# A change to a kernel

A Trainium2 kernel in raw Bass. Each change is traced through the code before it is run; then its result is given, and at the end why.

## The inputs

From the reference program:

~~~python
D_MODEL = 1024
BATCH = 1
SEQ = 1024
DEPTH = 2
GRID_W = 64
CTX_LEN = 256
HEAD_DIM = 64
GROUP_HEADS = 4
GROUP_WIDTH = GROUP_HEADS * HEAD_DIM
N_MIXERS = 4
MIX_WIDTH = N_MIXERS * GROUP_WIDTH
KV_HEADS = 2
KV_GROUPS = GROUP_HEADS // KV_HEADS
KV_WIDTH = KV_HEADS * HEAD_DIM
GDN_CONV = 3
GDN_CHUNK = 64
HGRN_CHUNK = 16
Q_BLOCK = 128
WINDOW = 128
ROPE_THETA = 10000.0
D_FF = 2816
FFN_CONV = 3
N_MOD = 6
EPS = 1e-6
NEG = -1e30
F32 = jnp.float32
IN_SIZES = (
    3 * GROUP_WIDTH,
    GROUP_WIDTH,
    2 * GROUP_HEADS,
    2 * GROUP_HEADS,
    GROUP_WIDTH,
    2 * KV_WIDTH,
    GROUP_WIDTH,
    2 * KV_WIDTH,
    GROUP_WIDTH,
    2 * GROUP_WIDTH,
    GROUP_WIDTH,
    GROUP_WIDTH,
)
IN_WIDTH = sum(IN_SIZES)
kernel_name = 'hybrid_parallel_heads_dit_block'
_drawn_inputs = setup_inputs
def setup_inputs(seed: int = 0) -> dict:
    key = jax.random.key(seed)
    ks = jax.random.split(key, 25)
    def normal(k, shape, scale):
        return jax.random.normal(k, shape, F32) * scale
    def gain(k, shape):
        return 1.0 + 0.05 * jax.random.normal(k, shape, F32)
    dt = jnp.exp(jax.random.uniform(ks[14], (DEPTH, 2, GROUP_HEADS), F32, math.log(1e-3), math.log(1e-1)))
    return {
        'x': normal(ks[0], (BATCH, SEQ, D_MODEL), 1.0),
        'c': normal(ks[1], (BATCH, D_MODEL), 1.0),
        'ctx': normal(ks[2], (BATCH, CTX_LEN, D_MODEL), 1.0),
        'c_ctx': normal(ks[3], (D_MODEL,), 1.0),
        'ada_w': normal(ks[4], (DEPTH, D_MODEL, N_MOD * D_MODEL), D_MODEL ** -0.5),
        'ada_b': normal(ks[5], (DEPTH, N_MOD * D_MODEL), 0.02),
        'norm_pre_mix': gain(ks[6], (DEPTH, D_MODEL)),
        'norm_post_mix': gain(ks[7], (DEPTH, D_MODEL)),
        'norm_pre_ffn': gain(ks[8], (DEPTH, D_MODEL)),
        'norm_post_ffn': gain(ks[9], (DEPTH, D_MODEL)),
        'w_in': normal(ks[10], (DEPTH, D_MODEL, IN_WIDTH), D_MODEL ** -0.5),
        'w_out': normal(ks[11], (DEPTH, MIX_WIDTH, D_MODEL), MIX_WIDTH ** -0.5),
        'gdn_conv_w': normal(ks[12], (DEPTH, GDN_CONV, 3 * GROUP_WIDTH), GDN_CONV ** -0.5),
        'gdn_a_log': jnp.log(jax.random.uniform(ks[13], (DEPTH, 2, GROUP_HEADS), F32, 1.0, 16.0)),
        'gdn_dt_bias': dt + jnp.log(-jnp.expm1(-dt)),
        'gdn_norm': gain(ks[15], (DEPTH, HEAD_DIM)),
        'attn_q_norm': gain(ks[16], (DEPTH, HEAD_DIM)),
        'attn_k_norm': gain(ks[17], (DEPTH, HEAD_DIM)),
        'swa_sink': normal(ks[18], (DEPTH, GROUP_HEADS), 0.5),
        'hgrn_lb_raw': normal(ks[19], (DEPTH, 2, GROUP_WIDTH), 0.5),
        'hgrn_norm': gain(ks[20], (DEPTH, HEAD_DIM)),
        'ffn_w_up': normal(ks[21], (DEPTH, D_MODEL, 2 * D_FF), D_MODEL ** -0.5),
        'ffn_conv_w': normal(ks[22], (DEPTH, FFN_CONV, 2 * D_FF), FFN_CONV ** -0.5),
        'ffn_conv_b': normal(ks[23], (DEPTH, 2 * D_FF), 0.02),
        'ffn_w_down': normal(ks[24], (DEPTH, D_FF, D_MODEL), D_FF ** -0.5),
    }
def setup_inputs(seed=0):
    import zlib
    import numpy as np
    out = dict(_drawn_inputs(seed))
    spreads = {}
    factors = {'gdn_norm': 2.953,
     'attn_q_norm': 8.0,
     'attn_k_norm': 8.0,
     'swa_sink': 59.076,
     'hgrn_lb_raw': 7.213,
     'hgrn_norm': 2.904,
     'ffn_conv_b': 4.096}
    for name, (base, spread) in spreads.items():
        noise = np.random.default_rng([zlib.crc32(name.encode()), seed]).standard_normal(out[name].shape)
        drawn = base * np.exp(spread * noise) if base else spread * noise
        out[name] = jnp.asarray(drawn.astype(out[name].dtype))
    for name, factor in factors.items():
        out[name] = (out[name] * factor).astype(out[name].dtype)
    return out
~~~

## The kernel

This version passes the check below. Parts that the changes do not touch are left out, as marked.

~~~python
from contextlib import ExitStack
import numpy as np
import concourse.bass as bass
from concourse import mybir
ALU = mybir.AluOpType
ACT = mybir.ActivationFunctionType
F32 = mybir.dt.float32
F32R = mybir.dt.float32r
U32 = mybir.dt.uint32
BF16 = mybir.dt.bfloat16
AX_X = mybir.AxisListType.X
P = 128
D_MODEL = 1024
SEQ = 1024
CTX = 256
T = SEQ + CTX
DEPTH = 2
HD = 64
H = 4
KD = D_MODEL // P
NT = T // P
# ... lines 22 to 27 stand in the diff
NEG = -1e30
T_HF, T_HI, T_BK, T_BV, T_CK, T_CV, T_GK, T_GV, T_GQ, T_Z, T_BQ, T_CQ, T_HQ, T_HG, T_BETA = (
    0, 4, 6, 7, 8, 9, 10, 12, 14, 16, 18, 20, 22, 24, 26)
# ... lines 31 to 48 left out
V_SINK = V_LB + DEPTH * 4
# ... lines 50 to 59 left out
C_EYE = C_BLK + P
# ... lines 61 to 65 left out
C_BAND = C_PAIR + 2 * PAIRS * HD
# ... lines 67 to 69 left out
N_BASE = C_EYE
N_MIX = C_BAND
# ... lines 72 to 102 left out
class Chip:
    def __init__(self, nc):
        self.nc = nc
        self.count = 0
# ... lines 107 to 112 left out
    def sb(self, stack, name, shape, dt=F32, side=None):
        return stack.enter_context(self.nc.sbuf_tensor(f"{name}_{self.count}", shape, dt, side=side))
    def twin(self, stack, name, shape):
        whole = self.sb(stack, name, shape)
        offset = self.nc.sbuf_base - 4 * int(np.prod(shape[1:]))
        return whole, self.nc.alloc_sbuf_tensor_at(f"{name}_rest_{self.count}", shape, F32R, offset=offset)
    def banks(self, stack, name, n):
        return stack.enter_context(self.nc.psum_tensor(f"{name}_{self.count}", [P, n * 512], F32))
    def sem(self, stack, name):
        return stack.enter_context(self.nc.semaphore(f"{name}_{self.count}"))
    def sems(self, stack, name, n):
        return [self.sem(stack, f"{name}{i}") for i in range(n)]
    def mark(self, name):
        if name not in self.lent:
            if len(self.lent) == len(self.marks):
                self.marks.append(Mark(self.sem(self.whole, f"mark{len(self.marks)}")))
            self.lent[name] = self.marks[len(self.lent)]
        return self.lent[name]
# ... lines 131 to 140 left out
class Mark:
    def __init__(self, sem):
        self.sem, self.base = sem, 0
    def at(self, n):
        return self.base + n
def load_phase(k, a):
    with k.phase() as st:
        own_a, vecs_dve, diff_act, own_v = (k.sem(st, s) for s in ("own_a", "vecs_dve", "diff_act", "own_v"))
        vecs_in, x_in = k.sem(st, "vecs_in"), k.sem(st, "x_in")
        with k.nc.Block() as block:
            @block.sync
            def _(sp):
                sp.dma_start(k.all_vecs[:, :, :], a["vecs"]).then_inc(vecs_in, 16)
                sp.dma_start(k.consts[:, :], a["consts"][:, 0:N_BASE]).then_inc(x_in, 16)
                sp.dma_start(k.ada_b[:, :], a["ada_b"]).then_inc(x_in, 16)
                sp.dma_start(k.cond[:, :, :], a["cond_cols"]).then_inc(x_in, 16)
                for t in range(2):
                    sp.dma_start(k.xT[:, t, :], a["xT"][:, t, :]).then_inc(k.x_tiles[t].sem, 16)
                sp.wait_ge(x_in, 48)
                sp.sem_inc(x_in, -48)
            @block.scalar
            def _(act):
                act.wait_ge(vecs_in, 16)
                act.sem_inc(vecs_in, -16)
                act.sem_inc(vecs_dve, 1)
                for l in range(DEPTH):
                    act.activation(k.all_sink[:, l], k.all_vecs[:, l, V_SINK:V_SINK + H], ACT.Copy,
                                   scale=-float(HD ** 0.5))
                    act.activation(k.all_expa[:, l], k.all_vecs[:, l, V_ALOG:V_ALOG + 1], ACT.Exp).then_inc(own_a, 1)
                    act.wait_ge(own_a, 1)
                    act.sem_inc(own_a, -1)
                act.activation(k.all_expa[:, :, :], k.all_expa[:, :, :], ACT.Copy, scale=-1.0).then_inc(own_a, 1)
                act.wait_ge(own_a, 1)
                act.sem_inc(own_a, -1)
                act.wait_ge(diff_act, 1)
                act.sem_inc(diff_act, -1)
                act.activation(k.all_lb[:, 1, 4:8], k.all_lb[:, 1, 0:4], ACT.Sigmoid, scale=-1.0)
                act.activation(k.all_lb[:, 1, 0:4], k.all_lb[:, 1, 0:4], ACT.Sigmoid).then_inc(own_a, 1)
                act.wait_ge(own_a, 1)
                act.sem_inc(own_a, -1)
            @block.vector
            def _(dve):
                dve.memset(k.eps[:, :], EPS)
                dve.memset(k.all_lb[:, 0, 0:4], 0.0)
                dve.memset(k.all_lb[:, 0, 4:8], 1.0).then_inc(own_v, 1)
                dve.wait_ge(own_v, 1)
                dve.sem_inc(own_v, -1)
                dve.wait_ge(vecs_dve, 1)
                dve.sem_inc(vecs_dve, -1)
                dve.tensor_tensor(k.all_lb[:, 1, 0:4], k.all_vecs[:, 1, V_LB + 4:V_LB + 8],
                                  k.all_vecs[:, 1, V_LB:V_LB + 4], ALU.subtract).then_inc(own_v, 1)
                dve.wait_ge(own_v, 1)
                dve.sem_inc(own_v, -1)
                dve.sem_inc(diff_act, 1)
# ... lines 195 to 218 left out
def row_factor(k, act, own, out, sums, width):
    act.activation(out, sums, ACT.Ln, scale=1.0 / width, bias=k.eps[:, 0:1]).then_inc(own, 1)
    act.wait_ge(own, 1)
    act.sem_inc(own, -1)
    act.activation(out, out, ACT.Exp, scale=-0.5).then_inc(own, 1)
    act.wait_ge(own, 1)
    act.sem_inc(own, -1)
class Norm:
    def __init__(self, k, st, n, m_shift, m_scale, sq, acc, r, ps, spill=None, ada=None):
# ... lines 228 to 235 left out
        self.cond_done, self.ada_done, self.rows_done, self.turned = (
            k.mark(s) for s in ("ada_cond", "ada_done", "ada_rows", "ada_turned"))
# ... lines 238 to 253 left out
    def scalar(self, act, between):
# ... lines 255 to 259 left out
        if self.ada is None:
            act.activation(self.ps[:, 0:n], self.r[:, 0:n], ACT.Copy).then_inc(self.root_dve, 1)
# ... lines 262 to 294 left out
    def vector(self, dve, between):
# ... lines 296 to 318 left out
        if self.ada is not None:
            between(0)
            between(1)
            dve.wait_ge(self.turned.sem, self.turned.at(1))
# ... lines 323 to 332 left out
        def scale(t):
# ... lines 334 to 355 left out
    def tensor(self, pe):
# ... lines 357 to 365 left out
        if self.ada is not None:
# ... lines 367 to 371 left out
            mm.then_inc(self.turned.sem, 1)
# ... lines 373 to 393 left out
def input_projection_phase(k, a, layer):
    with k.phase() as st:
# ... lines 396 to 404 left out
        own_a, own_v, mix_in = k.sem(st, "own_a"), k.sem(st, "own_v"), k.sem(st, "mix_in")
# ... lines 406 to 416 left out
        if layer == 0:
            early = k.h[:, :, :].rearrange("p t n -> p (t n)").rearrange("p (i c) -> p i c", c=2 * D_MODEL)
            late = ada_w[:, :, :, :].rearrange("p s n c -> p s (n c)")
            extra = k.banks(st, "ada_sums", 2)
# ... lines 421 to 433 left out
        def round_weights(act, s):
            act.wait_ge(w_in[s], 16)
            act.sem_inc(w_in[s], -16)
            act.activation(w_hi[:, s], raw[:, s], ACT.Copy).then_inc(own_a, 1)
# ... lines 438 to 440 left out
        def rest_of_weights(dve, s):
            dve.wait_ge(hi_dve[s], 1)
            dve.sem_inc(hi_dve[s], -1)
            dve.tensor_tensor(w_lo[:, s], raw[:, s], w_hi[:, s].bitcast(F32), ALU.subtract).then_inc(own_v, 1)
# ... lines 445 to 486 left out
        def collect_conv(act, s, tile, n, next_item):
# ... lines 488 to 494 left out
            act.activation(out[:, s, 0:n], ps[s][:, 0:n], ACT.Copy, scale=k.vec(V_GCONV + 6 + j)).then_inc(centre_done.sem, 1)
            round_weights(act, s)
            act.wait_ge(side_done.sem, side_done.at(sum(len(conv_parts(rows_of(t))) for t in range(T_GK, tile + 1))))
# ... lines 498 to 502 left out
        with k.nc.Block() as block:
            @block.sync
            def _(sp):
                norm.sync(sp)
                load(sp, 0, N_IN - 1)
                load(sp, 1, 0)
                if layer == 0:
                    sp.wait_ge(norm.turned.sem, norm.turned.at(1))
                sp.dma_start(k.cact[:, :, :], a["cond"]).then_inc(cond_in, 16)
                with sp.Fori(0, pairs - 1) as i:
# ... lines 513 to 519 stand in the diff
            def _(pe):
                if layer == 0:
                    norm.tensor(pe)
                multiply(pe, 0, T, (norm.even_pe, norm.odd_pe))
                with pe.Fori(0, whole_pairs) as i:
                    multiply(pe, 1, T)
                    multiply(pe, 0, T)
                with pe.Fori(0, pairs - whole_pairs) as i:
                    multiply(pe, 1, n_own)
                    multiply(pe, 0, n_own)
            @block.gpsimd
            def _(pool):
                norm.gpsimd(pool)
# ... lines 533 to 600 left out
def gate_phase(k, o, oT_tile, z_tile, gain_col, n, ahead=None):
    with k.phase() as st:
# ... lines 603 to 609 left out
        with k.nc.Block() as block:
            @block.sync
            def _(sp):
                for s in range(2):
                    sp.dma_start(z[:, s, 0:n], k.rows[z_tile + s][:, 0:n]).then_inc(z_in.sem, 16)
                if ahead is not None:
                    ahead(sp)
                sp.wait_ge(z_in.sem, z_in.at(32))
            @block.scalar
            def _(act):
                for s in range(2):
                    act.activation(sq[:, s, 0:n], o[:, s, 0:n], ACT.Square).then_inc(sq_done.sem, 1)
                act.preload_act_table_set("natural_log_exp_and_others")
                for s in range(2):
                    act.wait_ge(sum_done.sem, sum_done.at(s + 1))
                    act.activation(r[:, s, 0:n], ps[s][:, 0:n], ACT.Ln, scale=1.0 / HD, bias=k.eps[:, 0:1]).then_inc(ln_done.sem, 1)
                    act.wait_ge(ln_done.sem, ln_done.at(s + 1))
                    act.activation(r[:, s, 0:n], r[:, s, 0:n], ACT.Exp, scale=-0.5).then_inc(root_done.sem, 1)
            @block.tensor
            def _(pe):
                for s in range(2):
                    pe.wait_ge(sq_done.sem, sq_done.at(s + 1))
                    for lo, w in SEGS[0:2 if n == SEQ else 3]:
                        mm = pe.matmul(ps[s][:, lo:lo + w], k.const(C_BLK), sq[:, s, lo:lo + w], start=True, stop=True)
                    mm.then_inc(sum_done.sem, 1)
            @block.vector
            def _(dve):
                for s in range(2):
                    dve.tensor_scalar(gated[:, s, 0:n], o[:, s, 0:n], k.vec(gain_col), None, ALU.mult).then_inc(gain_done.sem, 1)
                dve.wait_ge(z_in.sem, z_in.at(32))
                for s in range(2):
                    dve.wait_ge(gain_done.sem, gain_done.at(s + 1))
                    dve.tensor_tensor(gated[:, s, 0:n], gated[:, s, 0:n], z[:, s, 0:n], ALU.mult).then_inc(gated_done.sem, 1)
                for s in range(2):
                    dve.wait_ge(gated_done.sem, gated_done.at(s + 1))
                    dve.wait_ge(root_done.sem, root_done.at(s + 1))
                    dve.tensor_tensor(k.oT[:, oT_tile + s, 0:n], gated[:, s, 0:n], r[:, s, 0:n], ALU.mult).then_inc(closed.sem, 1)
                dve.wait_ge(closed.sem, closed.at(2))
        for m in (sq_done, sum_done, ln_done, root_done, gain_done, gated_done, closed):
            m.base += 2
        z_in.base += 32
def chunk_of(d, i):
    return (i + NT - CTX // P) % NT if d == 0 else NT - 1 - i
def gdn_rows_phase(k, qkv, bg):
    with k.phase() as st:
# ... lines 655 to 657 left out
        lin, soft = k.sb(st, "lin", [HD, T]), k.sb(st, "soft", [HD, T])
        r = [factors[:, j, :] for j in range(4)]
        gates_in, rows_in, values_in = k.mark("gates_in"), [k.mark(f"rows_in{j}") for j in range(4)], k.mark("values_in")
# ... lines 661 to 666 stand in the diff
        with k.nc.Block() as block:
            @block.sync
            def _(sp):
                for j in range(2):
                    sp.dma_start(qkv[:, j, :], k.rows[T_GDN[j]]).then_inc(rows_in[j].sem, 16)
                sp.dma_start(bg[:, :], k.rows[T_BETA][0:HD]).then_inc(gates_in.sem, 16)
                for j in range(2, 4):
# ... lines 674 to 680 stand in the diff
                for j in range(2):
                    act.wait_ge(rows_in[j].sem, rows_in[j].at(16))
                    act.activation(sq[:, j, :], qkv[:, j, :], ACT.Square).then_inc(sq_done.sem, 1)
# ... lines 684 to 687 left out
                for j in range(4):
# ... lines 689 to 691 left out
                    act.activation(r[j], r[j], ACT.Exp, scale=-0.5).then_inc(root_done.sem, 1)
                    if j == 0:
                        act.wait_ge(less_done.sem, less_done.at(1))
                        act.activation(soft[g, :], soft[g, :], ACT.Exp).then_inc(exp_done.sem, 1)
# ... lines 696 to 700 left out
            def _(pool):
                for j in range(2, 4):
                    pool.wait_ge(rows_in[j].sem, rows_in[j].at(16))
                    pool.tensor_tensor(sq[:, j, :], qkv[:, j, :], qkv[:, j, :], ALU.mult).then_inc(pool_sq.sem, 1)
            @block.vector
            def _(dve):
# ... lines 707 to 713 left out
                dve.tensor_tensor(soft[g, :], soft[g, :], lin[g, :], ALU.subtract).then_inc(less_done.sem, 1)
# ... lines 715 to 728 left out
            def _(pe):
                for j in range(4):
                    if j < 2:
                        pe.wait_ge(sq_done.sem, sq_done.at(j + 1))
                    else:
                        pe.wait_ge(pool_sq.sem, pool_sq.at(j - 1))
                        pe.wait_ge(ln_done.sem, ln_done.at(j - 1))
                    for lo, w in SEGS:
                        mm = pe.matmul(ps[j % 2][:, lo:lo + w], k.const(C_BLK), sq[:, j, lo:lo + w],
                                       start=True, stop=True)
# ... lines 739 to 744 stand in the diff
        for m in (sq_done, pool_sq):
            m.base += 2
        for m in (sums_done, ln_done, root_done, unit_done):
            m.base += 4
def gdn_mixer_phase(k, qkv, bg_rows, out, with_ctx):
    with k.phase() as st:
# ... lines 751 to 771 left out
        after = k.sb(st, "after", [P, 2, NT, H])
# ... lines 773 to 848 left out
        with k.nc.Block() as block:
            @block.tensor
            def _(pe):
# ... lines 852 to 1077 left out
                def outputs_from_chunk(b, s, d):
# ... lines 1079 to 1087 left out
                    for a in both:
                        for p in both:
                            at = 2 * P * d + P * a + HD * r
                            mm = pe.matmul(O[half[p], at:at + HD], vn[d][half[r], p, a, :],
                                           attn[d][b % 3][half[r], 2 * a + p, :], start=False, stop=True,
                                           skip_group_check=True)
# ... lines 1094 to 1154 left out
            def _(act):
# ... lines 1156 to 1217 left out
                def key_solve(i):
# ... lines 1219 to 1223 left out
                    act.activation(wtn[:, :, :, :].rearrange("q d a t -> q (d a t)"), DT[:, :], ACT.Copy,
                                   scale=-1.0).then_inc(w_copied.sem, 1)
# ... lines 1226 to 1502 left out
def hgrn_mixer_phase(k, o, with_ctx):
    with k.phase() as st:
# ... lines 1505 to 1519 left out
        turned = [k.banks(st, f"turn{s}", 1) for s in range(2)]
        both = range(2)
        half = [slice(0, HD), slice(HD, P)]
        blocks = NT if with_ctx else SEQ // P
# ... lines 1524 to 1528 left out
        sig_done, rows_done, clear_done, masks_done, zero_done = (
# ... lines 1530 to 1532 left out
        dve_merged, act_merged, turn_done, turn_taken, add_done, tots_done, chunk_part, gathered, out_done, out_added = (
# ... lines 1534 to 1589 left out
        with k.nc.Block() as block:
            @block.sync
            def _(sp):
                for a in range(2):
                    for d in range(2):
                        if a:
                            sp.wait_ge(sig_done.sem, sig_done.at(d + 1))
                        sp.dma_start(raw[:, d, :], k.rows[T_HF + 2 * d + a]).then_inc(raw_in[d].sem, 16)
                    sp.dma_start(q[:, a, :], k.rows[T_HQ + a]).then_inc(q_in[a].sem, 16)
                    sp.dma_start(v[:, a, :], k.rows[T_HI + a]).then_inc(v_in[a].sem, 16)
                for a in range(2):
                    sp.wait_ge(v_in[a].sem, v_in[a].at(16))
# ... lines 1602 to 1665 left out
            def _(dve):
# ... lines 1667 to 1765 left out
                dve.wait_ge(zero_done.sem, zero_done.at(1))
# ... lines 1767 to 1779 left out
            def _(pool):
                def scale(a, l, g):
# ... lines 1782 to 1806 left out
            def _(pe):
# ... lines 1808 to 1859 left out
                def output(a, g):
# ... lines 1861 to 1867 left out
                    for c in range(c0, c0 + w):
                        for r in both:
                            for p in both:
                                at = 512 * r + HD * (c - c0)
                                mm = pe.matmul(place[half[p], at:at + HD], vt[half[r], a, c, half[p]],
                                               attn[half[r], a, p, c, :], start=(c == c0), stop=False,
                                               skip_group_check=True)
# ... lines 1875 to 1884 left out
                    mm.then_inc(out_done.sem, 1)
# ... lines 1886 to 1919 left out
        for m, count in ((sig_done, 4), (rows_done, 4), (clear_done, 1), (masks_done, 1), (zero_done, 1),
                         (diag_in, 4), (started, 2), (queries_scaled, 24), (diag_done, 2 * len(widths)), (diag_read, 2 * len(widths)),
                         (step_done, 24), (lv_done, 24), (dve_merged, 20), (act_merged, 4), (turn_done, 18),
                         (turn_taken, 18), (add_done, 8), (tots_done, 12), (chunk_part, 4), (gathered, 24), (out_done, 4), (out_added, 4)):
# ... lines 1924 to 1949 left out
def attention_rows_phase(k, rows, normed, extra, QA, QB, KA, KB, VO):
    with k.phase() as st:
# ... lines 1952 to 1958 left out
        vt_done, vo_done, hi_done, lo_dve, dup_in, zero_done = (
# ... lines 1960 to 1966 left out
        with k.nc.Block() as block:
            @block.sync
            def _(sp):
                if normed:
                    rows.load_values(sp)
                for g in range(2):
                    sp.wait_ge(hi_done.sem, hi_done.at(1 + g))
                    sp.dma_start(KB[own_rows[g], g, :].bitcast(F32), KA[own_rows[g], g, :].bitcast(F32)).then_inc(dup_in.sem, 16)
                for e in range(2):
                    for g in range(2):
                        sp.wait_ge(hi_done.sem, hi_done.at(3 + 2 * e + g))
                        sp.dma_start(QA[far_rows[g], 2 * g + e, :].bitcast(F32),
                                     QA[own_rows[g], 2 * g + e, :].bitcast(F32)).then_inc(dup_in.sem, 16)
                sp.wait_ge(dup_in.sem, dup_in.at(6 * 16))
            @block.scalar
            def _(act):
# ... lines 1983 to 1987 left out
                def factor(j):
# ... lines 1989 to 1992 left out
                    act.activation(r[j], r[j], ACT.Exp, scale=-0.5).then_inc(root_done.sem, 1)
                def values():
                    act.wait_ge(vt_done.sem, vt_done.at(1))
                    for g in range(2):
                        act.activation(VO[:, g, :, 0:HD],
                                       ps[1][:, 0:T].rearrange("p (c f) -> p c f", f=P)[:, :, HD * g:HD * (g + 1)],
                                       ACT.Copy).then_inc(vo_done.sem, 1)
# ... lines 2000 to 2009 left out
                for g in range(2):
                    act.activation(KA[own_rows[g], g, :], x[0][own_rows[g], :], ACT.Copy).then_inc(hi_done.sem, 1)
# ... lines 2012 to 2019 left out
            def _(dve):
# ... lines 2021 to 2045 left out
                def rest_of_keys():
                    for g in range(2):
                        dve.wait_ge(hi_done.sem, hi_done.at(g + 1))
                        dve.tensor_tensor(KA[far_rows[g], g, :], x[0][own_rows[g], :],
                                          KA[own_rows[g], g, :].bitcast(F32), ALU.subtract).then_inc(lo_dve.sem, 1)
                def rest_of_queries(e):
                    for g in range(2):
                        dve.wait_ge(hi_done.sem, hi_done.at(3 + 2 * e + g))
                        dve.tensor_tensor(QB[own_rows[g], 2 * g + e, :], x[1 + e][own_rows[g], :],
                                          QA[own_rows[g], 2 * g + e, :].bitcast(F32), ALU.subtract).then_inc(lo_dve.sem, 1)
# ... lines 2056 to 2080 left out
            def _(pool):
                def zero_queries(g):
                    return pool.memset(QB[far_rows[g], 2 * g:2 * g + 2, :].bitcast(F32), 0.0)
                if normed:
                    pool.memset(VO[:, :, :, HD:P], 1.0).then_inc(zero_done.sem, 1)
                    for g in range(2):
                        one = HD * (1 - g)
                        pool.wait_ge(zero_done.sem, zero_done.at(4 * g + 1))
                        zero_queries(g).then_inc(zero_done.sem, 1)
                        pool.wait_ge(zero_done.sem, zero_done.at(4 * g + 2))
                        pool.memset(KB[far_rows[g], g, :].bitcast(F32), 0.0).then_inc(zero_done.sem, 1)
                        pool.wait_ge(zero_done.sem, zero_done.at(4 * g + 3))
                        pool.memset(KB[one:one + 1, g, :].bitcast(F32), 1.0).then_inc(zero_done.sem, 1)
                        pool.wait_ge(zero_done.sem, zero_done.at(4 * g + 4))
                        pool.memset(KB[one + 32:one + 33, g, :].bitcast(F32), 1.0).then_inc(zero_done.sem, 1)
                    pool.wait_ge(zero_done.sem, zero_done.at(9))
                else:
                    for g in range(2):
                        zero_queries(g).then_inc(zero_done.sem, 1)
                        pool.wait_ge(zero_done.sem, zero_done.at(g + 1))
            @block.tensor
            def _(pe):
                def sums(j):
                    pe.wait_ge(sq_done.sem, sq_done.at(j + 1))
                    if j == 2:
                        pe.wait_ge(ln_done.sem, ln_done.at(1))
                    for lo, w in SEGS:
                        mm = pe.matmul(ps[j % 2][:, lo:lo + w], k.const(C_BLK), sq[j % 2][:, lo:lo + w],
                                       start=True, stop=True)
                    mm.then_inc(sums_done.sem, 1)
                if normed:
                    sums(0)
                    sums(1)
                    sums(2)
                    pe.wait_ge(ln_done.sem, ln_done.at(2))
                pe.wait_ge(k.v_ahead.sem, k.v_ahead.at(16))
                for c in range(NT):
                    mm = pe.transpose(ps[1][:, c * P:(c + 1) * P], v[:, c * P:(c + 1) * P], k.const(C_IDENT))
                mm.then_inc(vt_done.sem, 1)
        rows.close()
        if normed:
            for m in (sq_done, sums_done, ln_done, root_done, context_done, roped):
                m.base += 3
        for m, n in ((sin_done, 3), (cos_done, 3), (added, 3), (vt_done, 1), (vo_done, 2), (hi_done, 6), (lo_dve, 6),
                     (dup_in, 96), (zero_done, 9 if normed else 2)):
            m.base += n
class Queries:
    def __init__(self, g, heads, first, width, units, maxima):
        self.g, self.heads, self.first, self.width = g, heads, first, width
        self.units, self.maxima = units, maxima
def query_blocks(window, with_ctx):
    near_ctx = SEQ // P
    blocks = []
    for b in range(2):
        for h in range(H):
            q0 = 512 * b
            if not window:
                units = [[(j, h, q0, 512, 0, 0, ())] for j in (8, 9, 0, 1, 2, 3, 4, 5, 6, 7)]
                maxima = [(h, q0 + P * i, [(lo, n, lo) for lo, n in SEGS], (), 0, T) for i in range(4)]
            else:
                units = [[(near_ctx + j, h, q0, 512, 0, 0, ())] for j in range(2)]
                def piece(key, at):
                    lo, hi = max(key - 1, 4 * b), min(key + 1, 4 * b + 3)
                    bands = tuple((at + P * (c - lo), 2 if key < c else 1) for c in range(lo, hi + 1) if c != key)
                    return (key, h, P * lo, P * (hi + 1 - lo), at, P * (lo - 4 * b), bands)
                if b == 0:
                    units += [[piece(1, 0), piece(4, 384)], [piece(0, 0), piece(3, 256)], [piece(2, 0)]]
                else:
                    units += [[piece(6, 0), piece(3, 384)], [piece(7, 0), piece(4, 256)], [piece(5, 0)]]
                maxima = []
                for c in range(4 * b, 4 * b + 4):
                    lo, hi = max(c - 1, 0), min(c + 1, 7)
                    bands = (((512, 1),) if c > 0 else ()) + (((512 + P * (c + 1 - lo), 2),) if c < 7 else ())
                    maxima.append((h, P * c, [(SEQ, CTX, 256), (P * lo, P * (hi + 1 - lo), 512)], bands,
                                   256, 512 + P * (hi + 1 - lo)))
            blocks.append(Queries(h // 2, [h], q0, 512, units, maxima))
    if with_ctx:
        for g in range(2):
            units = [[(near_ctx + j, 2 * g + x, SEQ, CTX, CTX * x, CTX * x, ()) for x in range(2)] for j in range(2)]
# ... lines 2160 to 2180 stand in the diff
        scale = HD ** -0.5
        far = [HD * (1 - g) for g in range(2)]
        def maxima_after(n, i):
            last = len(blocks[n].units) - 1
            if window:
                here = [(n + 2, p) for p in range(4) if min(p, last) == i] if n + 2 < count else []
            elif n + 1 < 8:
                here = [(n + 1, i // 2)] if i % 2 == 0 and i < 8 else []
            elif n == 7 and with_ctx:
# ... lines 2190 to 2199 left out
        with k.nc.Block() as block:
            @block.sync
            def _(sp):
                if ahead is not None:
                    ahead.load(sp)
                    ahead.load_values(sp)
            @block.tensor
            def _(pe):
                def maximum(n, p):
                    h, q, keys, bands, lo, hi = blocks[n].maxima[p]
# ... lines 2210 to 2221 left out
                def max_rows(n):
                    g = blocks[n].g
# ... lines 2224 to 2226 left out
                    if n and window:
# ... lines 2228 to 2232 left out
                    mm.then_inc(mrow_done.sem, 1)
                def products(n, i):
                    g, u = blocks[n].g, first_unit[n] + i
# ... lines 2236 to 2242 stand in the diff
                                  start=True, stop=False)
                        mm = pe.matmul(turned[u % 2][:, at:at + w], KB[:, g, cols], QB[:, h, q:q + w],
                                       start=False, stop=True)
                        for b_at, which in bands:
                            mm = pe.matmul(turned[u % 2][:, b_at:b_at + P], masks[:, 0, :], masks[:, which, :],
                                           start=False, stop=True, skip_group_check=True)
                    mm.then_inc(s2_done.sem, 1)
                def values(n, i):
# ... lines 2251 to 2261 stand in the diff
                    maximum(0, p)
                max_rows(0)
                if window:
# ... lines 2265 to 2267 left out
                for n in range(count):
                    last = len(blocks[n].units) - 1
                    for i in range(last + 1):
                        if i < last:
# ... lines 2272 to 2282 stand in the diff
                    u = first_unit[n] + i
                    w = sum(piece[3] for piece in blocks[n].units[i])
# ... lines 2285 to 2292 stand in the diff
                    act.wait_ge(mrow_done.sem, mrow_done.at(n + 1))
                    place = QB[o:o + HD, b.heads[0]:b.heads[0] + len(b.heads), b.first:b.first + b.width]
                    act.activation(place, mrow[o:o + HD, 0:512].rearrange("p (a f) -> p a f", f=b.width), ACT.Copy)\
                        .then_inc(mhi_done.sem, 1)
                    if window:
                        if n >= 3:
                            act.wait_ge(den_done.sem, den_done.at(n - 2))
                        for e, h in enumerate(b.heads):
                            at = slice(e * b.width, (e + 1) * b.width)
                            ins = act.activation(sinks[HD:P, n % 3, at], mrow[o:o + HD, at], ACT.Exp,
                                                 scale=scale, bias=k.vecs[o:o + HD, V_SINK + h:V_SINK + h + 1])
                        ins.then_inc(sink_done.sem, 1)
                act.activation(masks[:, 0, :], k.const(C_IDENT), ACT.Copy)
# ... lines 2306 to 2311 stand in the diff
                    last = len(blocks[n].units) - 1
                    for i in range(last + 1):
                        if i < last:
                            exponential(n, i + 1)
                        elif n + 1 < count:
# ... lines 2317 to 2322 stand in the diff
                    lo, hi = blocks[n].maxima[p][4:6]
                    dve.wait_ge(s1_done.sem, s1_done.at(4 * n + p + 1))
# ... lines 2325 to 2328 left out
                    if p == 3:
                        dve.wait_ge(max_done.sem, max_done.at(4 * n + 4))
                        heads = blocks[n].heads
                        if window:
# ... lines 2333 to 2338 left out
                def rows(n):
# ... lines 2340 to 2345 left out
                    dve.tensor_tensor(place, mrow[o + 32:o + HD, 0:512].rearrange("p (a f) -> p a f", f=b.width),
                                      place.bitcast(F32), ALU.subtract).then_inc(mlo_done.sem, 1)
                def output(n):
                    b = blocks[n]
                    dve.wait_ge(pv_done.sem, pv_done.at(first_unit[n + 1]))
                    if window:
                        dve.wait_ge(sink_done.sem, sink_done.at(n + 1))
                        dve.tensor_tensor(share[:, n % 2, :], outs[n % 2][HD:P, 0:512], sinks[HD:P, n % 3, :],
                                          ALU.add).then_inc(den_done.sem, 1)
                        dve.wait_ge(den_done.sem, den_done.at(n + 1))
                        dve.reciprocal(share[:, n % 2, :], share[:, n % 2, :]).then_inc(share_done.sem, 1)
                    else:
                        dve.reciprocal(share[:, n % 2, :], outs[n % 2][HD:P, 0:512]).then_inc(share_done.sem, 1)
                    dve.wait_ge(share_done.sem, share_done.at(n + 1))
                    for e, h in enumerate(b.heads):
                        at = slice(e * b.width, (e + 1) * b.width)
                        ins = dve.tensor_tensor(
                            k.oT[HD * (h % 2):HD * (h % 2 + 1), oT_tile + b.g, b.first:b.first + b.width],
                            outs[n % 2][0:HD, at], share[:, n % 2, at], ALU.mult)
                    ins.then_inc(out_done.sem, 1)
# ... lines 2366 to 2368 left out
                if window:
                    for p in range(4):
                        maximum(1, p)
                for n in range(count):
                    for i in range(len(blocks[n].units)):
                        for m, p in maxima_after(n, i):
# ... lines 2375 to 2381 stand in the diff
        for m in (mrow_done, mhi_done, mlo_done, neg_done, share_done, out_done):
# ... lines 2383 to 2390 stand in the diff
        masks_in.base += 1
def full_rows(k, v):
    return RowsAhead(k, (T_BK, T_BQ, T_BQ + 1, T_BV), [k.oT[:, t, :] for t in (0, 1, 4)], [k.oT[:, t, :] for t in (2, 3, 5)], v)
def load_attention_ahead(k, a, sp):
    full_rows(k, None).load(sp)
    sp.dma_start(k.table[:, :], a["consts"][:, N_MIX:NC]).then_inc(k.table_ahead.sem, 16)
def attention_groups(k, a, with_ctx):
# ... lines 2398 to 2404 stand in the diff
        full = full_rows(k, extra[:, 0, :])
# ... lines 2406 to 2414 stand in the diff
        self.k, self.segs, self.orders = k, segs, orders
        self.m_gate, self.m_shift, self.m_scale = m_gate, m_shift, m_scale
# ... lines 2417 to 2420 left out
    names = ("sq1_done acc1_done sum1_done ln1_done r1_done scaled x_added sq2_done acc2_done sum2_done ln2_done r2_done "
             "h_done hi_done lo_done").split()
    def mark(self, name):
        return self.k.mark(name)
# ... lines 2425 to 2467 left out
    def exp1(self, act, s):
# ... lines 2469 to 2471 left out
        act.activation(self.r1[:, 0:w], self.r1[:, 0:w], ACT.Exp, scale=-0.5).then_inc(r1_done.sem, 1)
# ... lines 2473 to 2519 left out
        at = 256 * (s % 2)
# ... lines 2521 to 2529 left out
    def exp2(self, act, s):
        ln2_done, r2_done = self.mark("ln2_done"), self.mark("r2_done")
        act.wait_ge(ln2_done.sem, ln2_done.at(s + 1))
        act.activation(self.factor2_of(s), self.factor2_of(s), ACT.Exp, scale=-0.5).then_inc(r2_done.sem, 1)
# ... lines 2534 to 2556 left out
    def lower(self, dve, s, t):
        hi_done, lo_done = self.mark("hi_done"), self.mark("lo_done")
        dve.wait_ge(hi_done.sem, hi_done.at(8 * s + t + 1))
        dve.scalar_tensor_tensor(self.k.lo[:, t, self.cols(s)], self.k.h[:, t, self.cols(s)],
                                 self.mod(self.m_shift, s, t), self.k.hi[:, t, self.cols(s)].bitcast(F32),
                                 ALU.add, ALU.subtract).then_inc(lo_done.sem, 1)
# ... lines 2563 to 2568 left out
def segment_products(pe, place, w, rhs, cols, n_k, wait=None):
    for t in range(n_k):
        if wait is not None:
# ... lines 2572 to 2576 left out
def mix_out_ffn_phase(k, a, layer, n):
    with k.phase() as st:
# ... lines 2579 to 2598 left out
        def over(name, shape, offset, dt=F32):
# ... lines 2600 to 2632 left out
        w_hi_done, w_lo_done, o_hi_done, o_lo_done, out_done, evicted, spilled = (
# ... lines 2634 to 2683 left out
        def sync_group(sp, j, first=False, last=False):
# ... lines 2685 to 3175 left out
        for m, count in ((x_closed, KD - len(by_pool)), (x_closed_pool, len(by_pool)), (fmod_done, KD), (f_done, KD), (fsq_done, KD), (facc_done, KD - 1), (fsum_done, 1), (fln_done, 1),
                         (froot_done, 1), (fscaled, KD)):
# ... lines 3178 to 3181 left out
        for m, count in ((w_hi_done, len(loads)), (w_lo_done, len(loads)), (o_hi_done, end), (o_lo_done, end),
                         (out_done, end), (evicted, end), (spilled, 16 * (last + 1))):
            m.base += count
def build(nc, a):
    k = Chip(nc)
    with ExitStack() as st:
# ... lines 3188 to 3190 left out
        k.consts = k.sb(st, "consts", [P, N_BASE])
# ... lines 3192 to 3206 left out
        for layer in range(DEPTH):
            with_ctx = layer < DEPTH - 1
# ... lines 3209 to 3218 left out
                    k.mix = k.sb(mixers, "mix", [P, max(N_MIX - N_BASE, 2 * D_MODEL)], side="right")
# ... lines 3220 to 3252 left out
        for at in (0, 512):
# ... lines 3254 to 3294 left out
~~~

## The check

Each version is built for the chip and then run in the instruction-level simulator with its race detector on. The run must end, and the outputs must be finite and agree with the reference within bounds. A version can fail by a data race, a semaphore race, a deadlock, NaN or inf, wrong values, a read of memory that it has not written, or a refusal by the build. The simulator fills memory that was never written with NaN and refuses most reads of bytes that still belong to an earlier tile.

## Change 1, to the kernel above

~~~diff
--- before.py
+++ after.py
@@ -22,6 +22,7 @@
 D_FF = 2816
 KF = D_FF // P
 FG = 2
+MIX_AT = 221152
 N_FG = KF // FG
 N_MOD = 6
 EPS = 1e-6
@@ -513,7 +514,8 @@
                     load(sp, 0, i * 2 + 1)
                     load(sp, 1, i * 2 + 2)
                 load(sp, 0, N_IN - 2)
-                sp.dma_start(k.mix[:, 0:N_MIX - N_BASE], a["consts"][:, N_BASE:N_MIX]).then_inc(mix_in, 16)
+                k.mix_source = a["consts"][:, N_BASE:N_MIX]
+                sp.dma_start(k.mix[:, 0:N_MIX - N_BASE], k.mix_source).then_inc(mix_in, 16)
                 sp.wait_ge(mix_in, 16)
                 sp.sem_inc(mix_in, -16)
             @block.tensor
@@ -661,6 +663,7 @@
         lin_done, beta_done, minus_done, less_done, exp_done, plus_done, log_done, decay_sum, decay_done = (
             k.mark(m) for m in ("lin_done beta_done minus_done less_done exp_done plus_done log_done decay_sum "
                                 "decay_done").split())
+        mix_back = k.mark("mix_back")
         sq_done, pool_sq, sums_done, ln_done, root_done, unit_done = (
             k.mark(n) for n in "csq_done cpool_sq csums_done cln_done croot_done unit_done".split())
         g = slice(G_ROW, G_ROW + 2 * H)
@@ -674,7 +677,9 @@
                     sp.dma_start(qkv[:, j, :], k.rows[T_GDN[j]]).then_inc(rows_in[j].sem, 16)
                 for j in range(4, 6):
                     sp.dma_start(qkv[:, j, :], k.rows[T_GDN[j]]).then_inc(values_in.sem, 16)
+                sp.dma_start(k.mix[:, 0:N_MIX - N_BASE], k.mix_source).then_inc(mix_back.sem, 16)
                 sp.wait_ge(values_in.sem, values_in.at(32))
+                sp.wait_ge(mix_back.sem, mix_back.at(16))
             @block.scalar
             def _(act):
                 act.preload_act_table(ACT.Sigmoid)
@@ -739,6 +744,7 @@
                     mm.then_inc(sums_done.sem, 1)
         for m in [gates_in] + rows_in:
             m.base += 16
+        mix_back.base += 16
         values_in.base += 32
         for m in (lin_done, beta_done, minus_done, less_done, exp_done, plus_done, log_done, decay_sum, decay_done):
             m.base += 1
@@ -2160,21 +2166,25 @@
             maxima = [(2 * g + x, SEQ + P * i, [(SEQ, CTX, 256)], (), 256, 512) for x in range(2) for i in range(2)]
             blocks.append(Queries(g, [2 * g, 2 * g + 1], SEQ, CTX, units, maxima))
     return blocks
-def attention_phase(k, QA, QB, KA, KB, VO, oT_tile, window, with_ctx, ahead=None):
+def attention_phase(k, QA, QB, KA, KB, VO, extra, oT_tile, window, with_ctx, ahead=None):
     with k.phase() as st:
-        masks = k.sb(st, "masks", [P, 3, P], F32R)
-        prob = k.sb(st, "prob", [P, 3, 512])
+        masks = k.nc.alloc_sbuf_tensor_at(f"masks_{k.count}", [P, 3, P], F32R, offset=MIX_AT + 4 * 3 * 512)
+        VO, VO_lo = VO
+        VO_hi = k.sb(st, "VO_hi", [P, 2, NT, P], F32R)
+        prob_hi = k.nc.alloc_sbuf_tensor_at(f"prob_hi_{k.count}", [P, 3, 512], F32R, offset=MIX_AT)
+        prob, prob_lo = k.twin(st, "prob", [P, 3, 512])
         negm = k.sb(st, "negm", [P, 3, 4])
         share = k.sb(st, "share", [HD, 2, 512])
-        sinks = k.sb(st, "sinks", [P, 3, 512])
+        if window:
+            sinks = extra[:, 0:2, :].rearrange("p a n -> p (a n)")[:, 0:3 * 512].rearrange("p (a n) -> p a n", n=512)
         scores = k.banks(st, "scores", 3)
         turned = [k.banks(st, f"turned{s}", 1) for s in range(2)]
         outs = [k.banks(st, f"outs{s}", 1) for s in range(2)]
         mrow = k.banks(st, "mrow", 1)
         names = ("masks_in s1_done max_done neg_done mrow_done mhi_done mlo_done sink_done s2_done prob_done "
-                 "pv_done den_done share_done out_done").split()
+                 "pv_done den_done share_done out_done vo_hi_done vo_lo_done whole_done rest_done").split()
         masks_in, s1_done, max_done, neg_done, mrow_done, mhi_done, mlo_done, sink_done, s2_done, prob_done, \
-            pv_done, den_done, share_done, out_done = (k.mark(n) for n in names)
+            pv_done, den_done, share_done, out_done, vo_hi_done, vo_lo_done, whole_done, rest_done = (k.mark(n) for n in names)
         blocks = query_blocks(window, with_ctx)
         count = len(blocks)
         first_unit = [sum(len(b.units) for b in blocks[:n]) for n in range(count + 1)]
@@ -2236,7 +2246,7 @@
                     if i == 0:
                         pe.wait_ge(mlo_done.sem, mlo_done.at(n + 1))
                     if u >= 2:
-                        pe.wait_ge(prob_done.sem, prob_done.at(u - 1))
+                        pe.wait_ge(whole_done.sem, whole_done.at(u - 1))
                     for key, h, q, w, at, out, bands in blocks[n].units[i]:
                         cols = slice(key * P, (key + 1) * P)
                         pe.matmul(turned[u % 2][:, at:at + w], KA[:, g, cols], QA[:, h, q:q + w],
@@ -2251,11 +2261,18 @@
                     g, u = blocks[n].g, first_unit[n] + i
                     if i == 0 and n >= 2:
                         pe.wait_ge(out_done.sem, out_done.at(n - 1))
+                    pe.wait_ge(vo_lo_done.sem, vo_lo_done.at(g + 1))
                     pe.wait_ge(prob_done.sem, prob_done.at(u + 1))
                     for e, (key, h, q, w, at, out, bands) in enumerate(blocks[n].units[i]):
-                        mm = pe.matmul(outs[n % 2][:, out:out + w], VO[:, g, key, :], prob[:, u % 3, at:at + w],
-                                       start=(i == 0 and e == 0), stop=(i == len(blocks[n].units) - 1),
-                                       skip_group_check=True)
+                        for v in (VO_hi, VO_lo):
+                            pe.matmul(outs[n % 2][:, out:out + w], v[:, g, key, :], prob_hi[:, u % 3, at:at + w],
+                                      start=(i == 0 and e == 0 and v is VO_hi), stop=False, skip_group_check=True)
+                def values_of_rest(n, i):
+                    g, u = blocks[n].g, first_unit[n] + i
+                    pe.wait_ge(rest_done.sem, rest_done.at(u + 1))
+                    for key, h, q, w, at, out, bands in blocks[n].units[i]:
+                        mm = pe.matmul(outs[n % 2][:, out:out + w], VO_hi[:, g, key, :], prob_lo[:, u % 3, at:at + w],
+                                       start=False, stop=(i == len(blocks[n].units) - 1), skip_group_check=True)
                     mm.then_inc(pv_done.sem, 1)
                 pe.wait_ge(masks_in.sem, masks_in.at(1))
                 for p in range(4):
@@ -2272,11 +2289,16 @@
                             products(n, i + 1)
                         elif n + 1 < count:
                             products(n + 1, 0)
+                        if i:
+                            values_of_rest(n, i - 1)
+                        elif n:
+                            values_of_rest(n - 1, len(blocks[n - 1].units) - 1)
                         values(n, i)
                         for m, p in maxima_after(n, i):
                             maximum(m, p)
                         if rows_after(n, i):
                             max_rows(n + 1)
+                values_of_rest(count - 1, len(blocks[count - 1].units) - 1)
             @block.scalar
             def _(act):
                 def exponential(n, i):
@@ -2285,8 +2307,10 @@
                     act.wait_ge(s2_done.sem, s2_done.at(u + 1))
                     if u >= 3:
                         act.wait_ge(pv_done.sem, pv_done.at(u - 2))
+                    act.activation(prob_hi[:, u % 3, 0:w], turned[u % 2][:, 0:w], ACT.Exp, scale=scale)\
+                        .then_inc(prob_done.sem, 1)
                     act.activation(prob[:, u % 3, 0:w], turned[u % 2][:, 0:w], ACT.Exp, scale=scale)\
-                        .then_inc(prob_done.sem, 1)
+                        .then_inc(whole_done.sem, 1)
                 def rows(n):
                     b = blocks[n]
                     o = far[b.g]
@@ -2306,6 +2330,8 @@
                 act.activation(masks[:, 1:3, :],
                                k.table[:, 0:3 * P].rearrange("p (m f) -> p m f", f=P)[:, 0:3:2, :], ACT.Copy)\
                     .then_inc(masks_in.sem, 1)
+                for g in range(2):
+                    act.activation(VO_hi[:, g, :, :], VO[:, g, :, :], ACT.Copy).then_inc(vo_hi_done.sem, 1)
                 rows(0)
                 exponential(0, 0)
                 for n in range(count):
@@ -2317,6 +2343,19 @@
                             exponential(n + 1, 0)
                         if rows_after(n, i):
                             rows(n + 1)
+            @block.gpsimd
+            def _(pool):
+                for g in range(2):
+                    pool.wait_ge(vo_hi_done.sem, vo_hi_done.at(g + 1))
+                    pool.tensor_tensor(VO_lo[:, g, :, :], VO[:, g, :, :], VO_hi[:, g, :, :].bitcast(F32), ALU.subtract)\
+                        .then_inc(vo_lo_done.sem, 1)
+                for n in range(count):
+                    for i in range(len(blocks[n].units)):
+                        u = first_unit[n] + i
+                        w = sum(piece[3] for piece in blocks[n].units[i])
+                        pool.wait_ge(whole_done.sem, whole_done.at(u + 1))
+                        pool.tensor_tensor(prob_lo[:, u % 3, 0:w], prob[:, u % 3, 0:w], prob_hi[:, u % 3, 0:w].bitcast(F32),
+                                           ALU.subtract).then_inc(rest_done.sem, 1)
             @block.vector
             def _(dve):
                 def maximum(n, p):
@@ -2375,7 +2414,7 @@
                             maximum(m, p)
                         if rows_after(n, i):
                             rows(n + 1)
-                        if n and i == 0:
+                        if n and i == min(1, len(blocks[n].units) - 1):
                             output(n - 1)
                 output(count - 1)
                 dve.wait_ge(out_done.sem, out_done.at(count))
@@ -2383,8 +2422,10 @@
             m.base += count
         for m in (s1_done, max_done):
             m.base += 4 * count
-        for m in (s2_done, prob_done, pv_done):
+        for m in (s2_done, prob_done, pv_done, whole_done, rest_done):
             m.base += first_unit[count]
+        for m in (vo_hi_done, vo_lo_done):
+            m.base += 2
         if window:
             for m in (sink_done, den_done):
                 m.base += count
@@ -2398,7 +2439,7 @@
     with k.phase() as st:
         QA, QB = (k.sb(st, n, [P, H, T], F32R) for n in ("QA", "QB"))
         KA, KB = (k.sb(st, n, [P, 2, T], F32R) for n in ("KA", "KB"))
-        VO = k.sb(st, "VO", [P, 2, NT, P])
+        VO, VO_lo = k.twin(st, "VO", [P, 2, NT, P])
         assert k.nc.sbuf_base == k.table_at
         k.sb(st, "trig_place", [P, NC - N_MIX])
         extra = k.sb(st, "extra", [P, 3, T])
@@ -2406,9 +2447,9 @@
         window = RowsAhead(k, (T_CK, T_CQ, T_CQ + 1, T_CV), [k.oT[:, t, :] for t in (0, 1, 4)],
                            [k.oT[:, 5, :], extra[:, 0, :], extra[:, 1, :]], extra[:, 2, :])
         attention_rows_phase(k, full, True, extra, QA, QB, KA, KB, VO)
-        attention_phase(k, QA, QB, KA, KB, VO, 2, False, with_ctx, window)
+        attention_phase(k, QA, QB, KA, KB, (VO, VO_lo), None, 2, False, with_ctx, window)
         attention_rows_phase(k, window, False, extra, QA, QB, KA, KB, VO)
-        attention_phase(k, QA, QB, KA, KB, VO, 4, True, with_ctx)
+        attention_phase(k, QA, QB, KA, KB, (VO, VO_lo), extra, 4, True, with_ctx)
         k.table_ahead.base += 16
 class Refresh:
     def __init__(self, k, segs, orders, m_gate, m_shift, m_scale, y, sq1, sq2, acc1, acc2, r1, r2, sums):
~~~

### Trace

**Step 1. The hunks.**
- `MIX_AT = 221152` is a byte address used for placed tensors.
- The input projection stores `k.mix_source` and issues the same DMA into `k.mix`.
- `gdn_rows_phase` reloads `k.mix` under the mark `mix_back`, with a wait for 16 and a base step of 16.
- `attention_phase` places `masks` and `prob_hi` at `MIX_AT`, adds `VO_hi`, makes `prob`/`prob_lo` a twin, puts `sinks` in `extra`, and adds four marks.
- `products` waits on `whole_done`. `values` is split into two hi products plus `values_of_rest`.
- ScalarE computes the exponential twice and also writes `VO_hi`. GpSimd computes `VO_lo` and `prob_lo`.
- VectorE's `output(n-1)` moves to unit `min(1, last)`.
- Bases are stepped. `VO` becomes a twin in `attention_groups`, shared by both attention calls.

**Step 2. Placed tensors.** `prob_hi` takes 3*512*4 = 6144 bytes at 221152. `masks` takes 3*128*4 = 1536 bytes at 227296 and ends at 228832. `k.mix` is at least 2048*4 = 8192 bytes; from 221152 it would end at 229344, below 224 KiB = 229376. The allocation order that fixes the base of `k.mix` is left out. Both tensors fit if the constant is its base.

**Step 3. Are the constants in `k.mix` back before use?** Attention overwrites them. `gdn_rows_phase` issues the reload and waits `mix_back.at(16)` before its block ends, and `mix_back.base += 16` matches. The next layer's input projection loads them again. Full attention takes its rows through oT tiles 0, 1 and 4, which fits attention running before the gdn group, but the calls in `build` are left out. Printed lines show no reader in between.

**Step 4. Space.** Inside attention, `VO_hi` adds 2*10*128*4 = 10240 bytes, while `masks` (1536) and `sinks` (6144) leave, so growth is 2560 bytes. `prob` keeps its size. The total cannot be formed.

**Step 5. `sinks` in `extra`.** It needs 1536 floats of the 2560 in `extra[:, 0:2]`. The window call has no `ahead`, and its rows in `extra` are consumed in the preceding rows phase. The full call passes `None` and touches `sinks` only under `if window`. No collision.

**Step 6. `prob` rotation.** For u=0 ScalarE writes `prob_hi` slot 0 (`prob_done` 1), then `prob` slot 0 (`whole_done` 1). GpSimd waits `whole_done.at(1)` and writes `prob_lo` in place, raising `rest_done` to 1. For u=3, slot 0 is reused after `pv_done.at(1)`, which comes from the last matmul of `values_of_rest` for unit 0. That matmul waited on `rest_done`, and matmuls complete in program order, so the `prob_hi` reads are done too. `turned[0]` for u=2 waits `whole_done.at(1)`, after both reads of that bank. The last unit is served by the trailing `values_of_rest`.

**Step 7. Can the delayed product deadlock?** At unit u, TensorE issues products u+1, rest u-1, values u. Exponential u+1 needs `pv_done` = u-1, meaning rests through unit u-2, and these were issued one trip earlier. `output(n-1)` needs `pv_done.at(first_unit[n])`. Its last increment comes at block n, unit 0, before `values(n, 0)`. That values call for n=2 needs `out_done` 1, from `output(0)` in VectorE's block 1. For sinks, `rows(3)` needs `den_done` 1, also from `output(0)`, made in block 1. The maxima semaphore lines are partly left out; the printed order has no cycle.

**Step 8. PSUM flags.** Only the first hi product of a block has `start=True`. In a context block, the piece at columns 256:512 has `start=False`; its bits were cleared by that first start over the whole bank, so it overwrites and then accumulates. The rest of block n-1 goes to the other `outs` bank. Correct.

**Step 9. Operands.** GpSimd reads and writes SBUF only. `VO_hi` and `VO_lo` are written before the matmuls through `vo_lo_done.at(g + 1)`, which follows `vo_hi_done`.

**Step 10. What does the in-place `VO_lo` leave in `VO`?** `twin` places the second name at `sbuf_base` less the tensor's own size, so both names are the same bytes. GpSimd writes `VO_lo[:, g, :, :]` over all 128 columns, including HD:P. Those held 1.0 from `pool.memset(VO[:, :, :, HD:P], 1.0)`. ScalarE's F32R copy of 1.0 is exactly 1.0, so `VO_lo` there is 1.0 - 1.0 = 0. During full attention that is right: hi carries 1 and lo carries 0.

**Step 11. Are the ones rewritten before window attention?** The memset stands under `if normed:`. The second call is `attention_rows_phase(k, window, False, ...)`, whose GpSimd branch runs only `zero_queries(g)`; `zero_done` is counted 9 or 2 accordingly. `values()` writes only `VO[:, g, :, 0:HD]`. The printed lines never restore columns HD:P, and that function is untouched by the diff. In the window phase `VO_hi[..., HD:P]` copies 0 and `VO_lo` is 0 - 0 = 0.

**Step 12. Consequence.** Rows HD:P of `outs` should hold the sum of probabilities and now hold 0. VectorE adds `sinks`, so `share` is 1/exp(sink - m) instead of 1/(sum + exp(sink - m)). `swa_sink` is 0.5 * 59.076 ≈ 29.5 times a normal draw. Heads with a large positive sink have exp near 1 and barely change. Heads with a negative sink are divided by a tiny number, for example exp(-25) ≈ 1e-11, and dominate the mixer output. The bytes were written, so no unwritten read is reported, and every access is ordered.

**Step 13. Finite or not?** The window scores are not normalised by the gain of 8, so m is of order several. Underflow of exp(sink - m) to 0 needs a difference near -100, beyond three standard deviations. The reciprocal is then likely finite. Squares in the post-mix norm could exceed 3.4e38 if some head's sink lies below roughly -35. This is possible on the draw but not shown.

**Step 14. Weighing.** The certain fault on every schedule is the loss of the ones columns of `VO` before window attention, in both layers. The expected failure is finite but wrong values. Overflow to inf in a later square is the main rival. The unseen base of `k.mix` and the space total are smaller risks.

Verdict before the run: it gives wrong values (chance of passing: 3 in 100).

### Result

The version read memory that it had not written, or went out of bounds.

~~~text
RuntimeError: Attempt to read data for sbuf tensor VO_7 (id: 72) accessed memory that's potentially conflicting with
  - VO_rest_7_3614 (line 119, 
~~~

## Trying a fix

Steps 10 and 11 found it: `VO_rest_7_3614` is `twin`'s name from line 119, and its columns HD:P likely meet the read of `VO_7`. The message is cut. The second rows phase must rewrite the ones through `VO`, which cures both name and value.

~~~diff
--- before.py
+++ after.py
@@ -2105,4 +2105,6 @@
                         zero_queries(g).then_inc(zero_done.sem, 1)
                         pool.wait_ge(zero_done.sem, zero_done.at(g + 1))
+                    pool.memset(VO[:, :, :, HD:P], 1.0).then_inc(zero_done.sem, 1)
+                    pool.wait_ge(zero_done.sem, zero_done.at(3))
             @block.tensor
             def _(pe):
@@ -2129,5 +2131,5 @@
                 m.base += 3
         for m, n in ((sin_done, 3), (cos_done, 3), (added, 3), (vt_done, 1), (vo_done, 2), (hi_done, 6), (lo_dve, 6),
-                     (dup_in, 96), (zero_done, 9 if normed else 2)):
+                     (dup_in, 96), (zero_done, 9 if normed else 3)):
             m.base += n
 class Queries:
~~~

After the new memset and the `values()` copies, every byte of `VO` that ScalarE and GpSimd read in window attention was last written through `VO`, with ones in HD:P. GpSimd waits for the third count and the base steps by 3, so the marks stay level. No space is added. Remaining risks are a left-out reader of the overwritten `k.mix` before its reload, and a left-out wait on `zero_done`; passing is likelier than not. Chance of passing: 82 in 100.

The patched version passed the check.

The run confirms that the patch cures the fault: the ones are really restored, and the copies read them. It does not name the refused reader, and the patched version was not run on a chip. "must rewrite the ones" is too strong: keeping `VO_lo` and its matmul to columns 0:HD would also do. Nothing of the change is given up.

## Why change 1 failed

The deciding rule stands in the check's text: most reads of bytes that still belong to an earlier tile are refused. The message shows it applied to two tensor names over the same bytes. Before the change `VO` had one name and nothing overwrote its ones, so the memset of the first pass served both attention calls.

By the code a chip would be harmed too (not run): taking 1.0 to survive the F32R copy unchanged, the row sums would vanish from the window denominators.

The trace in hindsight. Steps 10 and 11 found the right lines. Step 12 went wrong with "The bytes were written, so no unwritten read is reported". It assumed that any earlier write satisfies the checker, although step 10 had itself stated that two names cover these bytes. Asking which name last wrote columns HD:P (`VO_lo`) and which name reads them next (`VO`) gives the refused read before any output of window attention exists.

Step 9 is true as far as it goes, but it followed the new names `VO_hi` and `VO_lo` and not the name `VO` that is read to make them. Steps 13 and 14 then weighed wrong values against inf, though the run stops at the read. `prob`, the other twin, is safe because ScalarE rewrites `prob[:, u % 3, 0:w]` in each unit before GpSimd reads that range. The patched version passed with nothing else changed, so the check met no second fault of change 1.

To carry over. When a change makes a tensor share its bytes with a second name and overwrites it in place, list for each later read under the first name which columns were rewritten under that name. A column left out that the second name overwrote, such as a constant set only in the first pass, is refused by this checker in most reads. It holds what the second name wrote, which is wrong data wherever the reader needs the old value.
